# A change to a kernel

A Trainium2 kernel in raw Bass. Each change is traced through the code before it is run; then its result is given, and at the end why.

## The inputs

From the reference program:

~~~python
D_MODEL = 2048
BATCH = 1
SEQ = 256
DEPTH = 1
DEC_BATCH = 8
DEC_SEQ = 4
PAST_LEN = 1024
PAGE_SIZE = 128
ATTN_WIDTH = D_MODEL // 2
SSM_WIDTH = D_MODEL - ATTN_WIDTH
HEAD_DIM = 64
N_HEADS = ATTN_WIDTH // HEAD_DIM
N_KV_HEADS = 4
Q_PER_KV = N_HEADS // N_KV_HEADS
KV_WIDTH = N_KV_HEADS * HEAD_DIM
WINDOW = 128
BLOCK = 128
SSM_GROUP = 16
N_SSM_GROUPS = SSM_WIDTH // SSM_GROUP
STATE_DIM = 64
D_FF = 4 * D_MODEL
PROJ_WIDTH = ATTN_WIDTH + 2 * KV_WIDTH + SSM_WIDTH
EPS = 1e-6
NEG_INF = -1e30
DT_MIN = 1e-3
DT_MAX = 1e-1
kernel_name = 'hymba_swa_sink_s5_step'
_drawn_inputs = setup_inputs
def setup_inputs(seed: int = 0) -> dict:
    key = jax.random.key(seed)
    ks = jax.random.split(key, 32)
    f32 = jnp.float32
    nrm = lambda k, shape, s: jax.random.normal(k, shape, f32) * s
    gain = lambda k, shape: 1.0 + 0.05 * jax.random.normal(k, shape, f32)
    L = DEPTH
    G, P, H = N_SSM_GROUPS, STATE_DIM, SSM_GROUP
    a_im_base = math.pi * jnp.arange(P, dtype=f32)
    return {
        'x_prompt': nrm(ks[0], (BATCH, SEQ, D_MODEL), 1.0),
        'x_sample': nrm(ks[1], (DEC_BATCH, DEC_SEQ, D_MODEL), 1.0),
        'cache_k': nrm(ks[2], (L, DEC_BATCH, WINDOW, N_KV_HEADS, HEAD_DIM), 1.0),
        'cache_v': nrm(ks[3], (L, DEC_BATCH, WINDOW, N_KV_HEADS, HEAD_DIM), 1.0),
        'state_ssm_re': nrm(ks[4], (L, DEC_BATCH, G, P), 0.3),
        'state_ssm_im': nrm(ks[5], (L, DEC_BATCH, G, P), 0.3),
        'attn_norm_g': gain(ks[6], (L, D_MODEL)),
        'w_in': nrm(ks[7], (L, D_MODEL, PROJ_WIDTH), D_MODEL ** -0.5),
        'q_norm_g': gain(ks[8], (L, HEAD_DIM)),
        'k_norm_g': gain(ks[9], (L, HEAD_DIM)),
        'attn_sinks': nrm(ks[10], (L, N_HEADS), 1.0),
        'ssm_A_re': -0.5 + 0.01 * jax.random.normal(ks[11], (L, G, P), f32),
        'ssm_A_im': a_im_base + 0.01 * jax.random.normal(ks[12], (L, G, P), f32),
        'ssm_log_dt': jax.random.uniform(ks[13], (L, G), f32, math.log(DT_MIN), math.log(DT_MAX)),
        'ssm_B_re': nrm(ks[14], (L, G, P, H), (2 * H) ** -0.5),
        'ssm_B_im': nrm(ks[15], (L, G, P, H), (2 * H) ** -0.5),
        'ssm_C_re': nrm(ks[16], (L, G, H, P), (2 * P) ** -0.5),
        'ssm_C_im': nrm(ks[17], (L, G, H, P), (2 * P) ** -0.5),
        'ssm_D': nrm(ks[18], (L, SSM_WIDTH), 1.0),
        'w_glu': nrm(ks[19], (L, SSM_WIDTH, SSM_WIDTH), SSM_WIDTH ** -0.5),
        'b_glu': nrm(ks[20], (L, SSM_WIDTH), 0.01),
        'attn_out_g': gain(ks[21], (L, ATTN_WIDTH)),
        'ssm_out_g': gain(ks[22], (L, SSM_WIDTH)),
        'w_out': nrm(ks[23], (L, D_MODEL, D_MODEL), D_MODEL ** -0.5),
        'mlp_norm_g': gain(ks[24], (L, D_MODEL)),
        'w_mlp_up': nrm(ks[25], (L, D_MODEL, D_FF), D_MODEL ** -0.5),
        'w_mlp_down': nrm(ks[26], (L, D_FF, D_MODEL), D_FF ** -0.5),
    }
def setup_inputs(seed=0):
    import zlib
    import numpy as np
    out = dict(_drawn_inputs(seed))
    spreads = {}
    factors = {'q_norm_g': 2.949, 'ssm_A_re': 18.937, 'b_glu': 24.761}
    for name, (base, spread) in spreads.items():
        noise = np.random.default_rng([zlib.crc32(name.encode()), seed]).standard_normal(out[name].shape)
        drawn = base * np.exp(spread * noise) if base else spread * noise
        out[name] = __import__('jax').numpy.asarray(drawn.astype(out[name].dtype))
    for name, factor in factors.items():
        out[name] = (out[name] * factor).astype(out[name].dtype)
    return out
~~~

## The kernel

This version passes the check below. Parts that the changes do not touch are left out, as marked.

~~~python
from contextlib import ExitStack
import concourse.bass as bass
import numpy as np
from concourse import mybir
F32 = mybir.dt.float32
F32R = mybir.dt.float32r
ALU = mybir.AluOpType
ACT = mybir.ActivationFunctionType
AX = mybir.AxisListType
D_MODEL, SEQ, DEC_BATCH, DEC_SEQ = 2048, 256, 8, 4
ATTN_WIDTH = SSM_WIDTH = D_MODEL // 2
HEAD_DIM, N_KV_HEADS, Q_PER_KV, WINDOW = 64, 4, 4, 128
# ... lines 13 to 18 left out
P = 128
SAMPLE = DEC_BATCH * DEC_SEQ
TOK = SEQ + SAMPLE
KT = D_MODEL // P
QT = ATTN_WIDTH // P
PAIRS = N_GROUPS // 2
CHUNK = 16
NCHUNK = SEQ // CHUNK
MASKED = -1e30
STEP_K, STEP_N = 2, 512
# ... lines 29 to 31 left out
GROUP_STEPS = KT // STEP_K
HALF_STEPS = GROUP_STEPS // 2
S_U0, S_KV, S_U1, S_Q0, S_Q1 = 0, 8, 16, 24, 32
S_WA = 40
S_GLU = S_WA + 4 * HALF_STEPS
S_WS = S_GLU + 2 * HALF_STEPS
S_MLP = S_WS + 4 * HALF_STEPS
# ... lines 39 to 54 stand in the diff
UNIT = {name: i for i, (name, _) in enumerate(UNITS)}
N_UNITS = len(UNITS)
STEPS_AT_END = {"g_u0": S_KV, "g_kv": S_U1, "g_u1": S_Q0, "g_q0": S_Q1, "g_q1": S_WA}
for _g in range(4):
    STEPS_AT_END[f"wa{_g}"] = S_WA + HALF_STEPS * (_g + 1)
    STEPS_AT_END[f"ws{_g}"] = S_WS + HALF_STEPS * (_g + 1)
    STEPS_AT_END[f"up{_g}"] = S_MLP + GROUP_STEPS * (_g + 1)
    if _g < 2:
        STEPS_AT_END[f"glu{_g}"] = S_GLU + HALF_STEPS * (_g + 1)
def steps_at_end(unit):
    if unit < N_UNITS:
# ... lines 66 to 72 stand in the diff
SMALL = {}
def _small_columns():
    at = 0
    for name, width in (("g_in", KT), ("g_mlp", KT), ("g_attn", QT), ("g_ssm", QT), ("d_skip", QT),
                        ("b_glu", QT), ("g_q", 1), ("g_k", 1), ("sink_rows", 2),
                        ("sinks", N_HEADS), ("a_re", PAIRS), ("a_im", PAIRS), ("log_dt", PAIRS),
                        ("h0", 2 * PAIRS * DEC_BATCH), ("eps", 1)):
        SMALL[name] = slice(at, at + width)
        at += width
    return at
N_SMALL = _small_columns()
CONST = {"ident": slice(0, 128), "ones": slice(128, 256), "head_mean": slice(256, 384),
# ... lines 85 to 90 stand in the diff
    with ctx:
        place = [16512]
        def sb(name, cols, dt=F32, at=None):
# ... lines 94 to 98 left out
        def sem(name):
            return ctx.enter_context(nc.semaphore(name))
        T4 = OUTS * TOK
        w_raw, _ = sb("w_raw", SLOTS * STEP_COLS)
        w_hi, _ = sb("w_hi", SLOTS * STEP_COLS, F32R)
        w_lo, _ = sb("w_lo", SLOTS * STEP_COLS, F32R)
        h_t, _ = sb("h_t", KT * TOK)
# ... lines 106 to 109 left out
        kv_t, _ = sb("kv_t", T4)
        v_tok, _ = sb("v_tok", 3 * KV_WIDTH)
        c_w, at_c = sb("c_w", 2 * PAIRS * 32)
        b_w, at_bw = sb("b_w", 2 * QT * P)
        powers, _ = sb("powers", 3 * PAIRS * CHUNK)
        t_1, at_t1 = sb("t_1", 2 * 16 * CHUNK)
        t_2, _ = sb("t_2", 2 * 16 * CHUNK)
        sq, at_sq = sb("sq", T4)
        au, _ = sb("au", T4)
        small, _ = sb("small", N_SMALL)
        const, _ = sb("const", N_CONST)
        r_b, _ = sb("r_b", TOK)
        ssq, _ = sb("ssq", TOK)
        stat, _ = sb("stat", 49)
        last_0, _ = sb("last_0", 2 * 16 * 9)
        x_g, _ = sb("x_g", KT * TOK, at=at_b)
        x_sq, _ = sb("x_sq", KT * TOK, at=at_b + 4 * KT * TOK)
        b_nat, _ = sb("b_nat", 2 * 1024, at=at_q)
        b_bar, _ = sb("b_bar", 2 * 1024, at=at_c)
        states, _ = sb("states", 2 * 16 * TOK, at=at_b)
        v_cache, _ = sb("v_cache", DEC_BATCH * KV_WIDTH, at=at_bw)
        a_hi_end = at_a + 4 * QT * 2 * TOK
        k_cache, _ = sb("k_cache", 2 * DEC_BATCH * WINDOW, at=at_a)
        s_samp, _ = sb("s_samp", 4 * 160, at=at_a + 8192)
        pt_samp, _ = sb("pt_samp", 512, at=at_a + 8192 + 2560)
        pt_new, _ = sb("pt_new", 512, at=at_a + 8192 + 2560 + 2048)
        at_bias = at_a + 8192 + 2560 + 2048 + 2048
        sample_bias, _ = sb("sample_bias", 4 * SAMPLE_KEYS, at=at_bias)
        samp_o, _ = sb("samp_o", 2 * P, at=at_bias + 2560)
        q_blk, _ = sb("q_blk", 2 * DEC_BATCH * 32, at=a_hi_end + 6144 + 6144)
        disc, _ = sb("disc", 14 * PAIRS, at=at_sq)
        ssq_part, _ = sb("ssq_part", TOK, at=at_t1)
        last_1, _ = sb("last_1", 2 * 16 * 9, at=at_bw)
        s_head, _ = sb("s_head", 4 * 384, at=a_hi_end)
        pt_head, _ = sb("pt_head", 2 * 4 * 384, at=a_hi_end + 6144)
        t_b, _ = sb("t_b", 2 * T4, at=at_q)
        s_relu, _ = sb("s_relu", 2 * T4, at=at_u)
# ... lines 147 to 153 left out
        a4 = mov_a[:, :].rearrange("p (k h t) -> p k h t", h=2, t=TOK)
# ... lines 155 to 159 left out
        kv3 = kv_t[:, :].rearrange("p (k t) -> p k t", t=TOK)
# ... lines 161 to 168 left out
        sq3 = sq[:, :].rearrange("p (k t) -> p k t", t=TOK)
        au3 = au[:, :].rearrange("p (k t) -> p k t", t=TOK)
# ... lines 171 to 174 left out
        ss3 = s_samp[:, :].rearrange("p (b s) -> p b s", b=4)
        pts = pt_samp[:, :].rearrange("p (g n h c) -> p g n h c", g=2, n=DEC_BATCH, h=2)
        ptn = pt_new[:, :].rearrange("p (g n h c) -> p g n h c", g=2, n=DEC_BATCH, h=2)
        sh3 = s_head[:, :].rearrange("p (b s) -> p b s", b=4)
# ... lines 179 to 196 left out
        def banks(unit, n=OUTS, cols=TOK):
# ... lines 198 to 202 left out
        const_loaded = sem("const_loaded")
# ... lines 204 to 212 left out
        psum_full = sem("psum_full")
        evacuated = [sem("evacuated_even"), sem("evacuated_odd")]
        dve_done = sem("dve_done")
# ... lines 216 to 219 left out
        x_lo = sem("x_lo")
        x_squared = sem("x_squared")
        x_summed = sem("x_summed")
# ... lines 223 to 226 left out
        bbar_ready = sem("bbar_ready")
        powers_ready = sem("powers_ready")
        c_ready = sem("c_ready")
        squared = sem("squared")
        rsqrt_ready = sem("rsqrt_ready")
        k_ready = sem("k_ready")
        q_ready = sem("q_ready")
        qblk_ready = sem("qblk_ready")
# ... lines 235 to 240 stand in the diff
        mix_gained = sem("mix_gained")
        mix_hi = sem("mix_hi")
        mix_lo = sem("mix_lo")
# ... lines 244 to 257 left out
        last_copied = sem("last_copied")
        q_blk_zero = sem("q_blk_zero")
        block = ctx.enter_context(nc.Block())
        def unit_free(pe, unit, past=0):
            if unit >= 2:
                pe.wait_ge(evacuated[unit % 2], past * 4 + evacuations(unit - 2))
        def unit_full(eng, unit, past=0):
            steps = steps_at_end(unit)
            if steps is None:
                eng.wait_ge(psum_full, small_units(unit))
            else:
                eng.wait_ge(step_used, past * BLOCK_STEPS + steps)
        def unit_read(eng, unit, past=0):
            eng.wait_ge(evacuated[unit % 2], past * 4 + evacuations(unit))
        @block.sync
        def _(sp):
# ... lines 274 to 277 left out
            sp.dma_start(small[:, :], ins["small"][:, :]).then_inc(small_loaded, 16)
# ... lines 279 to 285 left out
            sp.dma_start(const[:, :], ins["const"][:, :]).then_inc(const_loaded, 16)
# ... lines 287 to 313 left out
            for half, kept in enumerate((last_0, last_1)):
                sp.wait_ge(last_copied, half + 1)
# ... lines 316 to 322 left out
        def _(act):
            def hi_part(n, past=0):
                act.wait_ge(raw_loaded[n % SLOTS], past * (16 * BLOCK_STEPS // SLOTS) + (n // SLOTS + 1) * 16)
                if n >= SLOTS:
                    act.wait_ge(step_used, past * BLOCK_STEPS + n - SLOTS + 1)
                nc.scalar.activation(hi3[:, n % SLOTS, :], raw3[:, n % SLOTS, :], ACT.Copy) \
                    .then_inc(hi_split, 1)
            def hi_parts(steps, past=0):
                for n in steps:
                    hi_part(n, past)
            act.wait_ge(small_loaded, 16)
            nc.scalar.activation(disc3[:, DT, :], small[:, SMALL["log_dt"]], ACT.Exp).then_inc(disc_fun, 1)
            act.wait_ge(disc_arg, 1)
            nc.scalar.activation(disc3[:, MAG, :], disc3[:, AR, :], ACT.Exp).then_inc(disc_fun, 1)
            nc.scalar.activation(disc[:, SIN * PAIRS:(COS + 1) * PAIRS],
                                 disc[:, TH * PAIRS:(TC + 1) * PAIRS], ACT.Sin).then_inc(disc_fun, 1)
            for k in range(4):
                act.wait_ge(x_gained, k + 1)
                nc.scalar.activation(a4[:, 4 * k:4 * k + 4, 0, :], xg3[:, 4 * k:4 * k + 4, :], ACT.Copy) \
                    .then_inc(x_hi, 1)
                hi_part(k)
            nc.scalar.activation(x_sq[:, :], h_t[:, :], ACT.Square).then_inc(x_squared, 1)
            def root(unit, mean):
# ... lines 346 to 377 stand in the diff
            u = UNIT["kv_aux"]
            head_scale(u, sq3[:, 0:2, :], 2)
            b0 = 4 * (u % 2)
            nc.scalar.activation(v_tok[:, 0:512], psum[:, b0 + 2, 0:512], ACT.Copy).then_inc(evacuated[u % 2], 1)
            nc.scalar.activation(v_tok[0:SAMPLE, 512:768], psum[0:SAMPLE, b0 + 3, 0:256], ACT.Copy) \
                .then_inc(evacuated[u % 2], 1)
            unit_read(act, u)
            nc.scalar.activation(sq3[:, 0:2, :], sq3[:, 0:2, :], ACT.Exp, scale=-0.5).then_inc(rsqrt_ready, 1)
            hi_parts(range(28, 36))
# ... lines 387 to 400 stand in the diff
                    for b in range(4):
                        nc.scalar.activation(ss3[:, b, :], ss3[:, b, :], ACT.Exp, bias=stat[:, 36 + b:37 + b],
                                             accum_out=stat[:, 40 + b:41 + b])
                    nc.scalar.activation(stat[:, 44:48], stat[:, 44:48], ACT.Exp).then_inc(exp_ready, 1)
                    return
                for blk, cols in ((0, slice(0, 128)), (1, slice(128, 384))):
                    for b in range(4):
                        nc.scalar.activation(sh3[:, b, cols], sh3[:, b, cols], ACT.Exp,
# ... lines 409 to 414 stand in the diff
                if i >= 2 and i % 2 == 0:
                    unit_full(act, UNIT["pv0"])
                nc.scalar.activation(pt4[:, i % 2, :, :], banks(u, 4, 384), ACT.Copy) \
                    .then_inc(evacuated[u % 2], 1)
            def mix_parts(m, dst):
                act.wait_ge(mix_raw, m + 1)
                if m:
                    act.wait_ge(mix_summed, m)
                nc.scalar.activation(sq3, au3, ACT.Square).then_inc(mix_squared, 1)
                act.wait_ge(mix_gained, m + 1)
# ... lines 425 to 433 stand in the diff
            nc.scalar.activation(pt_samp[:, :], psum[:, b0, 0:512], ACT.Copy).then_inc(evacuated[u % 2], 1)
# ... lines 435 to 448 stand in the diff
            root(UNIT["rms_a"], 1.0 / ATTN_WIDTH)
            hi_parts(range(48, 56))
            unit_read(act, UNIT["y0"])
# ... lines 452 to 473 left out
            def h_parts(g):
                act.wait_ge(added, 4 + g + 1)
                act.wait_ge(h_summed, g) if g else act.wait_ge(mix_summed, 4)
                nc.scalar.activation(sq3, h3[:, 4 * g:4 * g + 4, :], ACT.Square).then_inc(h_squared, 1)
                act.wait_ge(h_gained, g + 1)
                nc.scalar.activation(a4[:, 4 * g:4 * g + 4, 0, :], au3, ACT.Copy).then_inc(h_hi, 1)
# ... lines 480 to 486 left out
            def relu_part(g, past=0, before=0):
                act.wait_ge(hid_ready, past * 4 + (before + g + 1))
# ... lines 489 to 504 left out
        def _(dve):
            own = [0]
            def link(ins_):
                own[0] += 1
                ins_.then_inc(dve_done, 1)
            def linked():
                dve.wait_ge(dve_done, own[0])
            def lo_part(n, past=0):
                if n in POOL_SPLITS:
                    return
                dve.wait_ge(hi_split, past * BLOCK_STEPS + n + 1)
# ... lines 516 to 518 left out
            def lo_parts(steps, past=0):
                for n in steps:
                    lo_part(n, past)
# ... lines 522 to 573 left out
            def lo_x(k):
                dve.wait_ge(x_hi, k + 1)
                tt(a4[:, 4 * k:4 * k + 4, 1, :], xg3[:, 4 * k:4 * k + 4, :],
                   a4[:, 4 * k:4 * k + 4, 0, :].bitcast(F32), ALU.subtract).then_inc(x_lo, 1)
# ... lines 578 to 584 left out
            nc.vector.tensor_reduce(ssq[:, :], xsq3.rearrange("p k t -> p t k"), AX.X, ALU.add).then_inc(x_summed, 1)
            lo_parts(range(4, 12))
            roots = [0]
            def one_over_root(unit):
                unit_read(dve, unit)
                roots[0] += 1
                nc.vector.reciprocal(r_b[:, :], r_b[:, :]).then_inc(r_ready, 1)
                dve.wait_ge(r_ready, roots[0])
            def project_out(name, dst):
                u = UNIT[name]
                unit_full(dve, u)
# ... lines 596 to 607 stand in the diff
                    tt(dst, dst, t2[:, ::-1, :, :], ALU.add).then_inc(scanned, 1)
                    return
                link(tt(dst, dst, t2[:, ::-1, :, :], ALU.add))
                linked()
# ... lines 612 to 624 left out
            def scan_inside(half, steps):
                re, im = by_pair(16 * half, NCHUNK)
                for s in steps:
                    multiply_add(prompt[:, :, :, :, s], re, im, prompt[:, :, :, :, s - 1], t1v, t2v)
            def scan_across(half, chunks):
                js = slice(16 * half, 16 * half + 16)
                re = pw4[:, 0, js, :].unsqueeze(1).to_broadcast([P, 2, 16, CHUNK])
                im = pw4[:, 1:3, js, :]
                for c in chunks:
                    carry = prompt[:, :, :, c - 1, CHUNK - 1].unsqueeze(3).to_broadcast([P, 2, 16, CHUNK])
                    multiply_add(prompt[:, :, :, c, :], re, im, carry, t1v, t2v, final=c == NCHUNK - 1)
            def states_there(half):
                unit_read(dve, UNIT[f"bu{half}_6"])
# ... lines 638 to 656 stand in the diff
                                               stat[:, 48:49], buf, ALU.mult, ALU.mult).then_inc(q_ready, 1)
            dve.wait_ge(q_blk_zero, 1)
            dve.wait_ge(q_ready, 2)
# ... lines 660 to 666 left out
            def y_out(half):
                u = UNIT[f"y{half}"]
                unit_full(dve, u)
                for o in range(4):
                    q = 4 * half + o
                    at = SMALL["d_skip"].start + q
                    done = nc.vector.scalar_tensor_tensor(u3[:, q, :], u3[:, q, :], small[:, at:at + 1],
                                                          banks(u)[:, o, :], ALU.mult, ALU.add)
                done.then_inc(evacuated[u % 2], 1)
            delta = const[:, CONST["delta"]]
            def soft_max(i):
                u = UNIT[f"sc{i}"]
                unit_full(dve, u)
                for b in range(4):
                    t, half = 2 * i + b // 2, b % 2
                    head = (2 * (t // 4) + half) * Q_PER_KV + t % 4
                    biased = nc.vector.scalar_tensor_tensor(sh3[:, b, :], delta, SLOPES[head],
                                                            banks(u, 4, 384)[:, b, :], ALU.mult, ALU.add)
                biased.then_inc(evacuated[u % 2], 1)
                unit_read(dve, u)
                link(nc.vector.tensor_reduce(stat[:, 0:4], sh3[:, :, 0:128], AX.X, ALU.max))
                link(nc.vector.tensor_reduce(stat[:, 4:8], sh3[:, :, 128:384], AX.X, ALU.max))
                linked()
                m = stat[:, 0:8].rearrange("p (k b) -> p k b", k=2)
                at = SMALL["sinks"].start + 4 * i
                sink = small[:, at:at + 4].unsqueeze(1).to_broadcast([P, 2, 4])
                link(tt(m, m, sink, ALU.max))
                linked()
                link(nc.vector.tensor_scalar(stat[:, 8:16], stat[:, 0:8], -1.0, None, ALU.mult))
# ... lines 696 to 713 stand in the diff
                dve.wait_ge(bias_loaded, 16)
                bias = sample_bias[:, :].rearrange("p (b s) -> p b s", b=4)
                tt(ss3, banks(u, 4, SAMPLE_KEYS), bias, ALU.add).then_inc(evacuated[u % 2], 1)
                unit_read(dve, u)
# ... lines 718 to 720 left out
                m = stat[:, 32:36].rearrange("p (g b) -> p g b", g=2)
                link(tt(m, m, sink, ALU.max))
                linked()
                link(nc.vector.tensor_scalar(stat[:, 36:40], stat[:, 32:36], -1.0, None, ALU.mult))
# ... lines 725 to 740 stand in the diff
                if m % 2 == 0:
                    nc.vector.tensor_reduce(ssq[:, :], sq3.rearrange("p k t -> p t k"), AX.X, ALU.add) \
# ... lines 743 to 748 left out
            def mix_lo_part(m, dst, hi):
                dve.wait_ge(mix_hi, m + 1)
                dve.wait_ge(mix_gained, m + 1)
                tt(dst, au3, hi.bitcast(F32), ALU.subtract).then_inc(mix_lo, 1)
            def attention_out(g):
# ... lines 754 to 757 left out
                nc.vector.tensor_copy(au3[:, :, 0:SEQ], banks(u, 4, SEQ)).then_inc(evacuated[u % 2], 1)
                unit_read(dve, UNIT["spv"])
                nc.vector.tensor_copy(au3[:, :, SEQ:TOK].rearrange("p r (n i) -> p r n i", i=DEC_SEQ),
                                      so3[:, g, :].rearrange("p (n r i) -> p r n i", r=Q_PER_KV, i=DEC_SEQ)) \
# ... lines 762 to 790 stand in the diff
                if m >= 2:
                    dve.wait_ge(added, m - 1)
                tt(tb4[:, m % 2, :, :], banks(u), over_tiles(r_b[:, :], OUTS), ALU.mult) \
# ... lines 794 to 805 stand in the diff
                dve.wait_ge(g_hi, m + 1)
                tt(a4[:, 8 + 4 * m:12 + 4 * m, 1, :], u3[:, 4 * m:4 * m + 4, :],
                   a4[:, 8 + 4 * m:12 + 4 * m, 0, :].bitcast(F32), ALU.subtract).then_inc(g_lo, 1)
            for m in range(2):
# ... lines 810 to 812 left out
                tt(au3, u3[:, 4 * m:4 * m + 4, :], tb4[:, m, :, :], ALU.mult).then_inc(mix_raw, 1)
# ... lines 814 to 845 left out
            def up_out(unit, g, past=0, split_before=0):
                unit_full(dve, unit, past)
                if g >= 2:
                    dve.wait_ge(hid_lo, past * 4 + (split_before + g - 1))
# ... lines 850 to 854 left out
            def down_out(g, past=0):
                unit = N_UNITS + g
                unit_full(dve, unit, past)
                dve.wait_ge(added, past * 4 + (8 + g - 1))
# ... lines 859 to 878 left out
        def _(pool):
            own = [0]
            def link(ins_):
                own[0] += 1
                ins_.then_inc(pool_done, 1)
            def linked():
                pool.wait_ge(pool_done, own[0])
# ... lines 886 to 896 left out
            tt(bbar4[:, 1, :, :], bbar4[:, 1, :, :], bnat4[:, 0, :, :], ALU.add).then_inc(bbar_ready, 1)
# ... lines 898 to 901 left out
            pool.wait_ge(x_lo, 4)
            n = 1
            while n < CHUNK:
# ... lines 905 to 917 left out
                if 2 * n == CHUNK:
                    minus_im.then_inc(powers_ready, 1)
# ... lines 920 to 923 left out
            def lo_parts(steps):
                for n in steps:
                    pool.wait_ge(hi_split, n + 1)
                    tt(lo3[:, n % SLOTS, :], raw3[:, n % SLOTS, :], hi3[:, n % SLOTS, :].bitcast(F32),
                       ALU.subtract).then_inc(lo_split[n % SLOTS], 1)
            def copy_last(half):
                pool.wait_ge(scanned, half + 1)
                if half:
                    unit_full(pool, UNIT["spv"])
                for r in range(2):
                    copied = nc.gpsimd.tensor_copy(last4[half][:, r, :, :], st4[:, r, :, SEQ - 1:TOK:DEC_SEQ])
                copied.then_inc(last_copied, 1)
# ... lines 936 to 942 left out
            lo_parts(range(S_WA, S_WA + SLOTS))
            copy_last(0)
            for g in range(4):
# ... lines 946 to 954 stand in the diff
                pool.wait_ge(hid_hi, past * 4 + (split_before + g + 1))
                tt(b4[:, 4 * g:4 * g + 4, 1, :], sr4[:, g % 2, :, :], b4[:, 4 * g:4 * g + 4, 0, :].bitcast(F32),
# ... lines 957 to 965 left out
                add_group(g, N_UNITS + g, g % 2, N_BLOCKS - 1)
        @block.tensor
# ... lines 968 to 976 stand in the diff
                        k = STEP_K * i + kk
                        if ready:
                            ready(k)
                        for o in range(OUTS):
                            out = banks(unit)[:, o, :]
                            w_h = hi4[:, n % SLOTS, kk, o * P:(o + 1) * P]
                            w_l = lo4[:, n % SLOTS, kk, o * P:(o + 1) * P]
                            x_h, x_l = mov[:, tile0 + k, 0, :], mov[:, tile0 + k, 1, :]
                            mm(out, w_h, x_h, start=k == 0, stop=False)
                            mm(out, w_h, x_l, start=False, stop=False)
                            last_mm = mm(out, w_l, x_h, start=False, stop=k == n_steps * STEP_K - 1)
                    last_mm.then_inc(step_used, 1)
            def parts_ready(signal, before=0):
                def ready(k):
                    if k % 4 == 0:
                        pe.wait_ge(signal, before + k // 4 + 1)
                return ready
            def sum_over_features(unit, signal, count):
# ... lines 995 to 1003 stand in the diff
                        j = 16 * half + 2 * k + jj
                        rows = slice(32 * (j % 4), 32 * (j % 4) + 32)
                        for r in range(2):
                            done = mm(banks(u)[:, 2 * jj + r, :], bw4[rows, r, j // 4, :], u3[rows, j // 4, :])
                    done.then_inc(psum_full, 1)
            def project_states(half):
                u = UNIT[f"y{half}"]
                unit_free(pe, u)
                pe.wait_ge(scanned, half + 1)
                pe.wait_ge(c_ready, 1)
                for o in range(4):
                    for jj in range(4):
                        j = 16 * half + 4 * o + jj
                        out = psum[32 * jj:32 * jj + 32, 4 * (u % 2) + o, 0:TOK]
                        for r in range(2):
                            done = mm(out, c4[:, r, j, :], st4[:, r, j % 16, :], start=r == 0, stop=r == 1)
                done.then_inc(psum_full, 1)
            def head_means(name, squares, n):
                u = UNIT[name]
                unit_free(pe, u)
                for k in range(n):
                    done = mm(banks(u)[:, k, :], head_mean, squares[:, k, :])
                return done
            def scores(i):
                u = UNIT[f"sc{i}"]
                unit_free(pe, u)
                for b in range(4):
                    t, rows = 2 * i + b // 2, slice(64 * (b % 2), 64 * (b % 2) + 64)
                    out = banks(u, 4, 384)[:, b, :]
                    mm(out[:, 0:128], q3[rows, t, 0:128], kv3[rows, t // 4, 0:128])
                    done = mm(out[:, 128:384], q3[rows, t, 128:256], kv3[rows, t // 4, 0:256])
                done.then_inc(psum_full, 1)
            def turn_probs(i, n_softmax):
                u = UNIT[f"pt{i}"]
                unit_free(pe, u)
                pe.wait_ge(probs_ready, n_softmax)
                for b in range(4):
                    for k in range(3):
                        cols = slice(128 * k, 128 * k + 128)
                        done = nc.tensor.transpose(banks(u, 4, 384)[:, b, cols], sh3[:, b, cols], ident)
                done.then_inc(psum_full, 1)
            def attend(g):
                u = UNIT[f"pv{g}"]
                unit_free(pe, u)
                unit_read(pe, UNIT[f"pt{2 * g}"])
                unit_read(pe, UNIT[f"pt{2 * g + 1}"])
                for r in range(4):
                    for half in range(2):
                        rows = slice(64 * half, 64 * half + 64)
                        cols = slice(64 * (2 * g + half), 64 * (2 * g + half) + 64)
                        probs = pt4[:, r // 2, 2 * (r % 2) + half, :]
                        out = psum[rows, 4 * (u % 2) + r, 0:SEQ]
                        mm(out[:, 0:128], v3[:, 0, cols], probs[:, 0:128])
# ... lines 1057 to 1063 stand in the diff
            unit_free(pe, u)
            pe.wait_ge(bbar_ready, 1)
            for r in range(2):
                for q in range(QT):
                    turned = nc.tensor.transpose(
# ... lines 1069 to 1077 stand in the diff
            b0 = 4 * (UNIT["kv_aux"] % 2)
            for g in range(2):
                for t in range(2):
                    nc.tensor.transpose(psum[:, b0 + 2, t * KV_WIDTH + g * P:t * KV_WIDTH + (g + 1) * P],
                                        kv3[:, 2 + g, t * P:(t + 1) * P], ident)
                turned = nc.tensor.transpose(psum[0:SAMPLE, b0 + 3, g * P:(g + 1) * P],
# ... lines 1084 to 1095 stand in the diff
            u = UNIT["ssc"]
            unit_free(pe, u)
            pe.wait_ge(qblk_ready, 1)
            pe.wait_ge(kc_loaded, 16)
            for g in range(2):
                for n in range(DEC_BATCH):
                    out = psum[32 * (n % 4):32 * (n % 4) + 32, 4 * (u % 2) + 2 * g + n // 4, :]
# ... lines 1103 to 1112 stand in the diff
            for b in range(4):
                nc.tensor.transpose(psum[:, 4 * (u % 2), b * P:(b + 1) * P], ss3[:, b, 0:WINDOW], ident)
                turned = nc.tensor.transpose(psum[0:SAMPLE, 4 * (u % 2) + 1, b * P:(b + 1) * P],
# ... lines 1116 to 1121 stand in the diff
            pe.wait_ge(vc_loaded, 16)
            for g in range(2):
                for half in range(2):
                    cols = slice(64 * (2 * g + half), 64 * (2 * g + half) + 64)
                    out = psum[64 * half:64 * half + 64, 4 * (u % 2) + g, 0:P]
                    mm(out, v3[0:SAMPLE, 2, cols], ptn[0:SAMPLE, g, :, half, :], stop=False)
                    for n in range(DEC_BATCH):
# ... lines 1129 to 1136 stand in the diff
            attend(1)
            gemm(UNIT["wa0"], S_WA, HALF_STEPS, a4, 0, ready=parts_ready(mix_lo))
            sum_over_features(UNIT["rms_a"], mix_summed, 2)
# ... lines 1140 to 1148 left out
            for g in range(2):
                gemm(UNIT[f"up{g}"], S_MLP + GROUP_STEPS * g, GROUP_STEPS, a4, 0,
                     ready=parts_ready(h_lo) if g == 0 else None)
# ... lines 1152 to 1154 left out
            def block_groups(kind, b):
                first, unit, mov = (4, N_UNITS, b4) if kind == "down" else (8, N_UNITS + 4, a4)
                for g in range(4):
                    def ready(k, g=g):
# ... lines 1159 to 1174 left out
def _lay_out(x):
# ... lines 1176 to 1191 left out
    for g in range(4):
        cols = slice(g * STEP_N, (g + 1) * STEP_N)
# ... lines 1194 to 1204 left out
    small = np.zeros((P, N_SMALL), f)
# ... lines 1206 to 1246 left out
    own = np.where(j <= i, -(i - j), MASKED)
    before = np.where(j >= i, -(i + P - j), MASKED)
# ... lines 1249 to 1252 left out
    for n4, half, r, i, g, nb in np.ndindex(4, 2, Q_PER_KV, DEC_SEQ, 2, 2):
# ... lines 1254 to 1283 left out
~~~

## The check

Each version is built for the chip and then run in the instruction-level simulator with its race detector on. The run must end, and the outputs must be finite and agree with the reference within bounds. A version can fail by a data race, a semaphore race, a deadlock, NaN or inf, wrong values, a read of memory that it has not written, or a refusal by the build. The simulator fills memory that was never written with NaN and refuses most reads of bytes that still belong to an earlier tile.

## Change 1, to the kernel above

~~~diff
--- before.py
+++ after.py
@@ -39,16 +39,15 @@
 N_BLOCKS = 4
 BLOCK_STEPS = 8 * GROUP_STEPS
 N_STEPS = S_MLP + N_BLOCKS * BLOCK_STEPS
-POOL_SPLITS = range(S_U1, S_WA + 16)
+POOL_SPLITS = range(12, S_WA + 16)
 UNITS = (
-    [("g_u0", 1), ("rms_x", 1), ("b_turn", 1), ("g_kv", 1)]
-    + [(f"bu0_{k}", 1) for k in range(8)]
-    + [("g_u1", 1), ("kv_aux", 3), ("g_q0", 1), ("g_q1", 1), ("qn0", 1), ("qn1", 1), ("y0", 1),
-       ("sc0", 1), ("ssc", 1)]
-    + [(f"bu1_{k}", 1) for k in range(8)]
-    + [("pt0", 1), ("sc1", 1), ("spt", 2), ("pt1", 1), ("spv", 1), ("pv0", 1), ("sc2", 1),
-       ("pt2", 1), ("sc3", 1), ("pt3", 1), ("pv1", 1),
-       ("wa0", 1), ("rms_a", 1), ("wa1", 1), ("wa2", 1), ("wa3", 1), ("y1", 1),
+    [("g_u0", 1), ("rms_x", 1), ("none", 0), ("b_turn", 1), ("g_kv", 1), ("bu0_0", 1)]
+    + [x for k in range(1, 8) for x in (("none", 0), (f"bu0_{k}", 1))]
+    + [("g_u1", 1), ("kv_aux", 3), ("g_q0", 1), ("g_q1", 1), ("qn0", 1), ("qn1", 1),
+       ("sc0", 1), ("ssc", 1), ("y0", 1), ("bu1_0", 1), ("bu1_1", 1), ("pt0", 1), ("sc1", 1),
+       ("bu1_2", 1), ("bu1_3", 1), ("spt", 2), ("pt1", 1), ("bu1_4", 1), ("bu1_5", 1),
+       ("sc2", 1), ("bu1_6", 1), ("bu1_7", 1), ("pv0", 1), ("spv", 1), ("pt2", 1), ("sc3", 1), ("pt3", 1),
+       ("pv1", 1), ("wa0", 1), ("rms_a", 1), ("wa1", 1), ("wa2", 1), ("wa3", 1), ("y1", 1),
        ("glu0", 1), ("glu1", 1), ("ws0", 1), ("rms_s", 1), ("ws1", 1), ("ws2", 1), ("ws3", 1),
        ("up0", 1), ("up1", 1), ("rms_h", 1), ("up2", 1), ("up3", 1)]
 )
@@ -66,7 +65,7 @@
         return STEPS_AT_END.get(UNITS[unit][0])
     return S_MLP + GROUP_STEPS * (4 + unit - N_UNITS + 1)
 def small_units(unit):
-    return sum(name not in STEPS_AT_END for name, _ in UNITS[:unit + 1])
+    return sum(name not in STEPS_AT_END and name != "none" for name, _ in UNITS[:unit + 1])
 def evacuations(unit):
     return sum(n for _, n in UNITS[unit % 2:unit + 1:2]) + len(
         range(N_UNITS + (unit - N_UNITS) % 2, unit + 1, 2))
@@ -85,6 +84,7 @@
          "delta": slice(384, 768)}
 N_CONST = 768
 SAMPLE_KEYS = WINDOW + SAMPLE
+ACROSS_BEFORE_Q1 = 11
 SLOPES = [2.0 ** (-8.0 * (h + 1) / N_HEADS) for h in range(N_HEADS)]
 def build_program(nc, ins, outs):
     ctx = ExitStack()
@@ -235,6 +235,7 @@
         scanned = sem("scanned")
         max_ready = sem("max_ready")
         exp_ready = sem("exp_ready")
+        sum_inverted = sem("sum_inverted")
         probs_ready = sem("probs_ready")
         mix_raw = sem("mix_raw")
         mix_squared = sem("mix_squared")
@@ -346,32 +347,31 @@
                 unit_full(act, unit)
                 nc.scalar.activation(r_b[:, :], banks(unit, 1)[:, 0, :], ACT.Sqrt, bias=eps, scale=mean) \
                     .then_inc(evacuated[unit % 2], 1)
-            hi_parts(range(4, 12))
-            act.wait_ge(const_loaded, 16)
+            hi_parts(range(4, 10))
             root(UNIT["rms_x"], 1.0 / D_MODEL)
             u = UNIT["b_turn"]
             unit_full(act, u)
             nc.scalar.activation(b_w[:, :].rearrange("p (b n) -> p b n", b=4), banks(u, 4, 512), ACT.Copy) \
                 .then_inc(evacuated[u % 2], 1)
-            hi_parts(range(12, 20))
-            def bu_out(half):
-                if half:
-                    unit_full(act, UNIT["y0"])
-                    act.wait_ge(last_copied, 1)
-                for k in range(8):
+            hi_parts(range(10, 14))
+            def bu_out(half, ks):
+                for k in ks:
                     u = UNIT[f"bu{half}_{k}"]
                     unit_full(act, u)
                     nc.scalar.activation(st4[:, :, 2 * k:2 * k + 2, :].rearrange("p r j t -> p j r t"),
                                          banks(u).rearrange("p (j r) t -> p j r t", r=2), ACT.Copy) \
                         .then_inc(evacuated[u % 2], 1)
+            act.wait_ge(powers_ready, 1)
+            act.wait_ge(x_summed, 1)
+            for k in range(6):
+                bu_out(0, [k])
+                hi_part(14 + k)
+            bu_out(0, [6, 7])
             unit_read(act, UNIT["g_kv"])
-            act.wait_ge(bbar_ready, 1)
-            act.wait_ge(powers_ready, 1)
             nc.scalar.activation(sq3[:, 0:2, :], kv3[:, 0:2, :], ACT.Square).then_inc(squared, 1)
-            bu_out(0)
+            hi_parts(range(20, 28))
             act.wait_ge(c_loaded, 16)
             nc.scalar.mul(c4[:, 1, :, :], c4[:, 1, :, :], -1.0).then_inc(c_ready, 1)
-            hi_parts(range(20, 28))
             def head_scale(unit, dst, n):
                 unit_full(act, unit)
                 nc.scalar.activation(dst, banks(unit, n), ACT.Ln, bias=eps).then_inc(evacuated[unit % 2], 1)
@@ -387,14 +387,16 @@
             unit_read(act, UNIT["g_q0"])
             act.wait_ge(k_ready, 1)
             nc.scalar.activation(sq3, q3[:, 0:4, :], ACT.Square).then_inc(squared, 1)
-            hi_parts(range(36, 44))
+            hi_parts(range(36, 40))
+            head_scale(UNIT["qn0"], sq3, 4)
+            unit_read(act, UNIT["qn0"])
+            nc.scalar.activation(sq3, sq3, ACT.Exp, scale=-0.5).then_inc(rsqrt_ready, 1)
+            hi_parts(range(40, 44))
             unit_read(act, UNIT["g_q1"])
             nc.scalar.activation(au3, q3[:, 4:8, :], ACT.Square).then_inc(squared, 1)
-            for u, buf in ((UNIT["qn0"], sq3), (UNIT["qn1"], au3)):
-                head_scale(u, buf, 4)
-            for u, buf in ((UNIT["qn0"], sq3), (UNIT["qn1"], au3)):
-                unit_read(act, u)
-                nc.scalar.activation(buf, buf, ACT.Exp, scale=-0.5).then_inc(rsqrt_ready, 1)
+            head_scale(UNIT["qn1"], au3, 4)
+            unit_read(act, UNIT["qn1"])
+            nc.scalar.activation(au3, au3, ACT.Exp, scale=-0.5).then_inc(rsqrt_ready, 1)
             def exps(i):
                 act.wait_ge(max_ready, i + 1)
                 if i == 1:
@@ -409,6 +411,20 @@
                                              bias=stat[:, 8 + 4 * blk + b:9 + 4 * blk + b],
                                              accum_out=stat[:, 16 + 4 * blk + b:17 + 4 * blk + b])
                 nc.scalar.activation(stat[:, 24:32], stat[:, 24:32], ACT.Exp).then_inc(exp_ready, 1)
+            def soft_scale(n_softmax):
+                act.wait_ge(sum_inverted, n_softmax + 1)
+                if n_softmax == 1:
+                    for b in range(4):
+                        scaled = nc.scalar.activation(ss3[:, b, :], ss3[:, b, :], ACT.Copy,
+                                                      scale=stat[:, 40 + b:41 + b])
+                    scaled.then_inc(probs_ready, 1)
+                    return
+                for blk, cols in ((0, slice(0, 128)), (1, slice(128, 384))):
+                    for b in range(4):
+                        at = 16 + 4 * blk + b
+                        scaled = nc.scalar.activation(sh3[:, b, cols], sh3[:, b, cols], ACT.Copy,
+                                                      scale=stat[:, at:at + 1])
+                scaled.then_inc(probs_ready, 1)
             def pt_out(i):
                 u = UNIT[f"pt{i}"]
                 unit_full(act, u)
@@ -425,9 +441,15 @@
                 nc.scalar.activation(dst, au3, ACT.Copy).then_inc(mix_hi, 1)
             exps(0)
             exps(1)
-            bu_out(1)
+            soft_scale(0)
+            soft_scale(1)
+            unit_full(act, UNIT["y0"])
+            act.wait_ge(last_copied, 1)
+            bu_out(1, range(0, 2))
             pt_out(0)
             exps(2)
+            bu_out(1, range(2, 4))
+            soft_scale(2)
             u = UNIT["spt"]
             unit_full(act, u)
             b0 = 4 * (u % 2)
@@ -435,14 +457,18 @@
             nc.scalar.activation(pt_new[0:SAMPLE, :], psum[0:SAMPLE, b0 + 1, 0:512], ACT.Copy) \
                 .then_inc(evacuated[u % 2], 1)
             pt_out(1)
+            bu_out(1, range(4, 6))
+            exps(3)
+            bu_out(1, range(6, 8))
+            soft_scale(3)
             u = UNIT["spv"]
             unit_full(act, u)
             nc.scalar.activation(so3, psum[:, 4 * (u % 2):4 * (u % 2) + 2, 0:P], ACT.Copy) \
                 .then_inc(evacuated[u % 2], 1)
-            exps(3)
             mix_parts(0, a4[:, 0:4, 0, :])
             pt_out(2)
             exps(4)
+            soft_scale(4)
             pt_out(3)
             mix_parts(1, a4[:, 4:8, 0, :])
             hi_parts(range(44, 48))
@@ -596,12 +622,10 @@
                 tt(dst, banks(u), over_tiles(r_b[:, :], OUTS), ALU.mult).then_inc(evacuated[u % 2], 1)
             one_over_root(UNIT["rms_x"])
             project_out("g_u0", u3[:, 0:4, :])
-            lo_parts(range(12, 20))
-            project_out("g_kv", kv3)
             def multiply_add(dst, re, im, src, t1, t2, final=False):
                 link(tt(t1, re, src, ALU.mult))
                 link(tt(t2, im, src, ALU.mult))
-                linked()
+                dve.wait_ge(dve_done, own[0] - 1)
                 link(tt(dst, dst, t1, ALU.add))
                 linked()
                 if final:
@@ -638,19 +662,20 @@
                 unit_read(dve, UNIT[f"bu{half}_7"])
             dve.wait_ge(powers_ready, 1)
             states_there(0)
+            project_out("g_kv", kv3)
             scan_sample(0)
-            scan_inside(0, range(1, 5))
+            scan_inside(0, range(1, 10))
             project_out("g_u1", u3[:, 4:8, :])
-            scan_inside(0, range(5, 9))
             dve.wait_ge(rsqrt_ready, 1)
             nc.vector.scalar_tensor_tensor(kv3[:, 0:2, :], kv3[:, 0:2, :], small[:, SMALL["g_k"]],
                                            sq3[:, 0:2, :], ALU.mult, ALU.mult).then_inc(k_ready, 1)
-            scan_inside(0, range(9, 16))
+            link(nc.vector.tensor_scalar(stat[:, 48:49], small[:, SMALL["g_q"]], HEAD_DIM ** -0.5, None, ALU.mult))
+            scan_inside(0, range(10, 16))
+            scan_across(0, range(1, 4))
             project_out("g_q0", q3[:, 0:4, :])
-            scan_across(0, range(1, 9))
+            scan_across(0, range(4, ACROSS_BEFORE_Q1))
             project_out("g_q1", q3[:, 4:8, :])
-            link(nc.vector.tensor_scalar(stat[:, 48:49], small[:, SMALL["g_q"]], HEAD_DIM ** -0.5, None, ALU.mult))
-            scan_across(0, range(9, 16))
+            scan_across(0, range(ACROSS_BEFORE_Q1, CHUNK))
             for m, buf in ((0, sq3), (1, au3)):
                 dve.wait_ge(rsqrt_ready, 2 + m)
                 nc.vector.scalar_tensor_tensor(q3[:, 4 * m:4 * m + 4, :], q3[:, 4 * m:4 * m + 4, :],
@@ -696,18 +721,11 @@
                 linked()
                 tt(stat[:, 24:32].rearrange("p (k b) -> p k b", k=2), sink,
                    stat[:, 8:16].rearrange("p (k b) -> p k b", k=2), ALU.add).then_inc(max_ready, 1)
-            def soft_scale(i, n_softmax):
+            def invert_sum(n_softmax):
                 dve.wait_ge(exp_ready, n_softmax)
                 link(tt(stat[:, 16:24], stat[:, 16:24], stat[:, 24:32], ALU.add))
                 linked()
-                link(nc.vector.reciprocal(stat[:, 16:24], stat[:, 16:24]))
-                linked()
-                for blk, cols in ((0, slice(0, 128)), (1, slice(128, 384))):
-                    for b in range(4):
-                        at = 16 + 4 * blk + b
-                        scaled = nc.vector.tensor_scalar(sh3[:, b, cols], sh3[:, b, cols], stat[:, at:at + 1],
-                                                         None, ALU.mult)
-                scaled.then_inc(probs_ready, 1)
+                nc.vector.reciprocal(stat[:, 16:24], stat[:, 16:24]).then_inc(sum_inverted, 1)
             def sample_max():
                 u = UNIT["ssc"]
                 unit_full(dve, u)
@@ -725,16 +743,11 @@
                 linked()
                 tt(stat[:, 44:48].rearrange("p (g b) -> p g b", g=2), sink,
                    stat[:, 36:40].rearrange("p (g b) -> p g b", g=2), ALU.add).then_inc(max_ready, 1)
-            def sample_scale():
+            def invert_sample_sum():
                 dve.wait_ge(exp_ready, 2)
                 link(tt(stat[:, 40:44], stat[:, 40:44], stat[:, 44:48], ALU.add))
                 linked()
-                link(nc.vector.reciprocal(stat[:, 40:44], stat[:, 40:44]))
-                linked()
-                for b in range(4):
-                    scaled = nc.vector.tensor_scalar(ss3[:, b, :], ss3[:, b, :], stat[:, 40 + b:41 + b], None,
-                                                     ALU.mult)
-                scaled.then_inc(probs_ready, 1)
+                nc.vector.reciprocal(stat[:, 40:44], stat[:, 40:44]).then_inc(sum_inverted, 1)
             def mix_gain(m, name):
                 dve.wait_ge(mix_squared, m + 1)
                 tt(au3, au3, gain(name, slice(4 * (m % 2), 4 * (m % 2) + 4)), ALU.mult).then_inc(mix_gained, 1)
@@ -762,29 +775,33 @@
                     .then_inc(mix_raw, 1)
                 mix_gain(g, "g_attn")
                 mix_lo_part(g, a4[:, 4 * g:4 * g + 4, 1, :], a4[:, 4 * g:4 * g + 4, 0, :])
-            y_out(0)
+            done = [0]
+            def scan_more(n):
+                for k in range(done[0], min(done[0] + n, 2 * (CHUNK - 1))):
+                    if k < CHUNK - 1:
+                        scan_inside(1, [k + 1])
+                    else:
+                        scan_across(1, [k - CHUNK + 2])
+                done[0] += n
             soft_max(0)
             sample_max()
-            soft_scale(0, 1)
-            sample_scale()
+            y_out(0)
+            invert_sum(1)
+            invert_sample_sum()
+            soft_max(1)
+            invert_sum(3)
+            soft_max(2)
+            invert_sum(4)
             states_there(1)
             scan_sample(1)
-            scan_inside(1, range(1, 3))
-            soft_max(1)
-            scan_inside(1, range(3, 5))
-            soft_scale(1, 3)
-            scan_inside(1, range(5, 7))
-            soft_max(2)
-            scan_inside(1, range(7, 9))
-            soft_scale(2, 4)
             attention_out(0)
-            scan_inside(1, range(9, 11))
+            scan_more(1)
             soft_max(3)
-            scan_inside(1, range(11, 13))
-            soft_scale(3, 5)
-            scan_inside(1, range(13, 16))
+            scan_more(2)
+            invert_sum(5)
+            scan_more(4)
             attention_out(1)
-            scan_across(1, range(1, 5))
+            scan_more(2)
             def scale_out(name, m):
                 u = UNIT[name]
                 unit_full(dve, u)
@@ -794,12 +811,13 @@
                     .then_inc(evacuated[u % 2], 1)
             one_over_root(UNIT["rms_a"])
             scale_out("wa0", 0)
-            scan_across(1, range(5, 8))
+            scan_more(4)
             scale_out("wa1", 1)
-            scan_across(1, range(8, 11))
+            scan_more(4)
             scale_out("wa2", 2)
-            scan_across(1, range(11, 16))
+            scan_more(4)
             scale_out("wa3", 3)
+            scan_more(30)
             lo_parts(range(56, 60))
             y_out(1)
             for m in range(2):
@@ -946,9 +964,8 @@
                 n = S_WA + SLOTS + 4 * g
                 if g < 3:
                     lo_parts(range(n, n + 4))
-                if g == 3:
-                    copy_last(1)
                 add_group(g, UNIT[f"wa{g}"], g % 2)
+            copy_last(1)
             for g in range(4):
                 add_group(g, UNIT[f"ws{g}"], g % 2)
             def relu_lo(g, past=0, split_before=0):
@@ -968,9 +985,11 @@
         def _(pe):
             def mm(out, lhs_t, rhs, start=True, stop=True):
                 return nc.tensor.matmul(out, lhs_t, rhs, start=start, stop=stop)
-            def gemm(unit, first_step, n_steps, mov, tile0, past=0, past_units=0, ready=None):
-                unit_free(pe, unit, past_units)
-                for i in range(n_steps):
+            def gemm(unit, first_step, n_steps, mov, tile0, past=0, past_units=0, ready=None, part=None):
+                part = part or range(n_steps)
+                if part.start == 0:
+                    unit_free(pe, unit, past_units)
+                for i in part:
                     n = first_step + i
                     pe.wait_ge(lo_split[n % SLOTS], past * (BLOCK_STEPS // SLOTS) + (n // SLOTS + 1))
                     for kk in range(STEP_K):
@@ -995,9 +1014,10 @@
                 unit_free(pe, unit)
                 pe.wait_ge(signal, count)
                 mm(banks(unit, 1)[:, 0, :], ones, ssq[:, :]).then_inc(psum_full, 1)
-            def project_pairs(half):
+            def project_pairs(half, ks):
+                unit_read(pe, UNIT["b_turn"])
                 unit_read(pe, UNIT[f"g_u{half}"])
-                for k in range(8):
+                for k in ks:
                     u = UNIT[f"bu{half}_{k}"]
                     unit_free(pe, u)
                     for jj in range(2):
@@ -1057,7 +1077,7 @@
                         mm(out[:, 128:256], v3[:, 0, cols], probs[:, 128:256], stop=False)
                         done = mm(out[:, 128:256], v3[:, 1, cols], probs[:, 256:384], start=False)
                 done.then_inc(psum_full, 1)
-            gemm(UNIT["g_u0"], S_U0, GROUP_STEPS, a4, 0, ready=parts_ready(x_lo))
+            gemm(UNIT["g_u0"], S_U0, GROUP_STEPS, a4, 0, ready=parts_ready(x_lo), part=range(6))
             pe.wait_ge(const_loaded, 16)
             sum_over_features(UNIT["rms_x"], x_summed, 1)
             u = UNIT["b_turn"]
@@ -1069,9 +1089,12 @@
                         banks(u, 4, 512)[:, 2 * r + q // 4, (q % 4) * P:(q % 4 + 1) * P],
                         bbar4[:, r, 4 * q:4 * q + 4, :].rearrange("p j c -> p (j c)"), ident)
             turned.then_inc(psum_full, 1)
-            gemm(UNIT["g_kv"], S_KV, GROUP_STEPS, a4, 0)
-            unit_read(pe, UNIT["b_turn"])
-            project_pairs(0)
+            gemm(UNIT["g_u0"], S_U0, GROUP_STEPS, a4, 0, part=range(6, GROUP_STEPS))
+            gemm(UNIT["g_kv"], S_KV, GROUP_STEPS, a4, 0, part=range(2))
+            for k in range(6):
+                project_pairs(0, [k])
+                gemm(UNIT["g_kv"], S_KV, GROUP_STEPS, a4, 0, part=range(k + 2, k + 3))
+            project_pairs(0, [6, 7])
             gemm(UNIT["g_u1"], S_U1, GROUP_STEPS, a4, 0)
             pe.wait_ge(squared, 1)
             head_means("kv_aux", sq3, 2)
@@ -1084,12 +1107,12 @@
                                              kv3[:, 2 + g, SEQ:TOK], ident)
             turned.then_inc(psum_full, 1)
             gemm(UNIT["g_q0"], S_Q0, GROUP_STEPS, a4, 0)
-            gemm(UNIT["g_q1"], S_Q1, GROUP_STEPS, a4, 0)
+            gemm(UNIT["g_q1"], S_Q1, GROUP_STEPS, a4, 0, part=range(4))
             pe.wait_ge(squared, 2)
             head_means("qn0", sq3, 4).then_inc(psum_full, 1)
+            gemm(UNIT["g_q1"], S_Q1, GROUP_STEPS, a4, 0, part=range(4, GROUP_STEPS))
             pe.wait_ge(squared, 3)
             head_means("qn1", au3, 4).then_inc(psum_full, 1)
-            project_states(0)
             pe.wait_ge(k_ready, 1)
             pe.wait_ge(q_ready, 1)
             scores(0)
@@ -1103,10 +1126,11 @@
                     mm(out[:, 0:WINDOW], qb4[:, g, n, :], kc4[:, g, n, :])
                     done = mm(out[:, WINDOW:WINDOW + SAMPLE], qb4[:, g, n, :], kv3[:, g, SEQ:TOK])
             done.then_inc(psum_full, 1)
-            project_pairs(1)
+            project_states(0)
+            project_pairs(1, range(0, 2))
             turn_probs(0, 1)
-            pe.wait_ge(q_ready, 2)
             scores(1)
+            project_pairs(1, range(2, 4))
             u = UNIT["spt"]
             unit_free(pe, u)
             pe.wait_ge(probs_ready, 2)
@@ -1116,6 +1140,11 @@
                                              ss3[:, b, WINDOW:WINDOW + SAMPLE], ident)
             turned.then_inc(psum_full, 1)
             turn_probs(1, 3)
+            project_pairs(1, range(4, 6))
+            pe.wait_ge(q_ready, 2)
+            scores(2)
+            project_pairs(1, range(6, 8))
+            attend(0)
             u = UNIT["spv"]
             unit_free(pe, u)
             unit_read(pe, UNIT["spt"])
@@ -1129,8 +1158,6 @@
                         done = mm(out[:, 16 * n:16 * n + 16], vc3[:, n, cols], pts[:, g, n, half, :],
                                   start=False, stop=n == DEC_BATCH - 1)
             done.then_inc(psum_full, 1)
-            attend(0)
-            scores(2)
             turn_probs(2, 4)
             scores(3)
             turn_probs(3, 5)
~~~

### Trace

1. Diff in order.
- POOL_SPLITS starts at 12. UNITS gains eight `none` entries and reorders sc, y0, bu1, pv0 and spv; `small_units` skips `none`.
- New semaphore `sum_inverted`.
- ACT: the `const_loaded` wait goes, `hi_parts` is regrouped, `bu_out` is split, a new `soft_scale` writes sh3/ss3.
- DVE: the dve_done wait in `multiply_add` drops by one, g_kv moves behind `states_there(0)`, the scan is spread by `scan_more`, scaling leaves DVE.
- Pool: `copy_last(1)` follows all four wa adds.
- PE: `gemm` gains `part`; g_u0, g_kv and g_q1 are cut; the order changes; `q_ready` 2 moves.

2. Numbering. g_u0 0, rms_x 1, none 2, b_turn 3, g_kv 4, bu0_k 5+2k (5 to 19), g_u1 20, kv_aux 21, g_q0 22, g_q1 23, qn0 24, qn1 25, sc0 26, ssc 27, y0 28, bu1_0/1 29/30, pt0 31, sc1 32, bu1_2/3 33/34, spt 35, pt1 36, bu1_4/5 37/38, sc2 39, bu1_6/7 40/41, pv0 42, spv 43, pt2 44, sc3 45, pt3 46, pv1 47, wa0 48. PE issues small units in this order, so psum_full counts match. `none` adds 0 evacuations, so bu0_1 (7) waits for those through 5. wa0 was 40 and is 48: later parities stand.

3. Do cut gemms share banks with what runs inside them? g_u0 is in banks 0-3, rms_x and b_turn in 4-7. g_kv is in 0-3, all bu0 in 4-7. g_q1 is in 4-7, qn0 in 0-3. By the Trainium skill's page on PSUM, a starting matmul clears bits only in its own bank, so the open sums survive.

4. g_u0's second part has no `ready`. The first covers k=0..11, so waits x_lo 1, 2, 3; steps 6 and 7 read k=12..15, which need x_lo 4. Is that ordered? PE has met `x_summed` 1, incremented by DVE's reduce, and step 6 needs lo_split of `lo_part(6)`, issued after it. The lo_x calls are in left-out lines 578-584 ahead of the reduce; no printed later line calls lo_x. VectorE is strict FIFO per the skill's TensorE page, and the increment fires on completion. Covered.

5. Startup cycle? The Pool ranges (S_WA+SLOTS+12 = S_WA+16) give SLOTS=4, so hi_part(n) needs step_used n-3. hi 9 needs 6; PE's first part gives 6. root and b_turn follow, then steps 6 and 7 release hi 10 and 11 (7, 8). g_kv waits for g_u0's evacuation; DVE reaches that after lo 11, whose hi needed 8. Steps 8 and 9 give 10, enough for hi 13. Loop trip k=0: step 10 gives 11, hi 14 needs 11; k=3: 14 and 14; k=5: 16 and hi 19 needs 16. No cycle.

6. Who splits lo 12 to 15? DVE skips them. Pool's first calls are in left-out lines and cannot be read; that they follow POOL_SPLITS stays unverified. Slot 0's lo_split passes from DVE's n=8 to Pool's n=12; hi 12 needs step_used 9, hence step 8 after its lo_split, so the increments are ordered.

7. `states` shares bytes with x_g and x_sq. bu_out now waits `powers_ready` (Pool, past x_lo 4) and `x_summed`: both DVE readers are done. disc under sq is protected by powers_ready and by b_turn, which PE fills after bbar_ready. ACT's eps is in `small`, so losing const_loaded is harmless; PE keeps that wait.

8. g_kv evacuation now follows bu0_7. ACT evacuates bu0_6/7 before `unit_read(act, g_kv)`, so no circle. g_u1 (20) waits for it. hi 27 needs 24, which g_u1 provides; hi 35 needs 32, from g_q0; hi 39 needs 36, from four g_q1 steps; hi 43 needs 40 from the rest.

9. `multiply_add`: own[0]-1 is t1's increment. t1 and t2 increments come from one FIFO engine, so t2 cannot supply the value first. Could adding into dst disturb the running t2 product? Inside, src is s-1; across, it is chunk c-1; dst is s or c. Disjoint. `linked()` before the second add covers t2. scan_sample is left out. stat[:,48] is linked and drained by later scans.

10. sc1 drops the q_ready 2 wait: t is 2 and 3, in the first four tiles, covered by q_ready 1. sc2 reads t=4, 5 after q_ready 2.

11. soft_scale: DVE increments sum_inverted in order prompt 0, sample, 1, 2, 3; ACT waits 1 to 5 likewise. ACT reads its own Exp result after exp_ready then DVE then sum_inverted, so the same-engine read is ordered. SBUF [P,1] scale is an ACTIVATE operand per the skill's ScalarE page; on Copy specifically the Trainium skill does not say, though nothing printed excludes it. sh3 is single: soft_max(1) writes it after sc1 full, which PE issues after pt0's transposes. Same for pt1/sc2 and pt2/sc3.

12. Middle cycle? bu1_3 needs sc1 evacuated; DVE does that without ACT's `bu_out(1, range(2, 4))`. exps(2) needs max_ready 3, from that soft_max. pt1 needs probs_ready 3, from soft_scale(2). sc2 needs bu1_4; bu1_7 needs sc2, evacuated by DVE. pv0 needs bu1_6, spv needs bu1_7, pt2 needs pv0 through attention_out(0), which waits spv; ACT copies spv before mix_parts(0). pt3 needs probs_ready 5, after invert_sum(5). All move.

13. Reuse. mov_a's first 18432 bytes hold k_cache to samp_o; mix 0 writes bytes 0 to 9216 after spv, so past ssc and spt; mix 1 writes after so3 was read. q_blk is under pt buffer 1, written after ssc. pt_out(2) waits pv0. bu_out(1) waits y0 and last_copied 1, which Pool gives after lo 43, whose hi precedes. SP's v_cache wait over b_w is left out.

14. scan_more: 1+2+4+2+4+4+4=21, then 21..29. k=0 gives inside 1, k=14 inside 15, k=15 across 1, k=29 across 15 with `final`, so scanned reaches 2. wa3's evacuation precedes it and Pool's copy_last(1) follows add_group(3): no circle. The copy still precedes later adds, hence b4's writers.

15. Forecast: no printed line gives a fault. The riskiest access is PE reading tiles 12 to 15 in g_u0's second part, closed by the x_summed wait and `lo_part(6)` in DVE's FIFO. Doubt remains over Pool's unseen split range and SP's unseen waits. A pass is expected.

Verdict before the run: it passes the check (chance of passing: 80 in 100).

### Result

The version failed with a data race.

~~~text
RaceCondition: Single-core race (core 0)
WRITE(mov_b_54) without proper synchronization with prior op READ(states_76) which is Pool instruction #84, but this WRITE is only synchronized with Pool instructions through #83.
Prior Instruction I-2860 :  PL TensorCopy wait:S[psum_full]>=31 out=[dt.float32@last_1_87_set:[[288, 128], [1, 144]]] in=[dt.float32@states_76_set+255:[[9216, 128], [288, 16], [4, 9]]] 
Current Instruction I-722 : ACT Activation wait:S[mix_gained]>=3 out=[dt.float32r@mov_b_54_set:[[9216, 128], [576, 4], [1, 288]]] in=[dt.float32@au_65_set:[[1152, 128], [1, 1152]], 0, 1, 0] func=ActivationFunctionType.Copy  update:S[mix_hi]++1
~~~

## Trying a fix

The message pairs Pool's first `copy_last(1)` copy, #84 (output `last_1`, wait psum_full 31, reading `states`), with ACT's write into `mov_b`, which waits mix_gained 3: `mix_parts` at m=2. Both buffers start at `at_b`. Before the change the copy preceded `add_group` 3. Now it follows, and needs `scanned` 2, which DVE gives in `scan_more(30)`, after `wa3`. ACT is ordered only through Pool #83, likely the last operation of `add_group` 3, so step 14 fails where it says the copy still precedes b4's writers. The moved `copy_last(1)` set this off. ACT must learn that the first copy is complete before its first `mov_b` write; `last_copied` 2 says that of both copies. A wait there keeps the new Pool order and rests on no left-out `added` wait. `mix_lo_part` follows through `mix_hi`; half 0 already has its `last_copied` 1 wait.

~~~diff
--- before.py
+++ after.py
@@ -439,4 +439,6 @@
                 nc.scalar.activation(sq3, au3, ACT.Square).then_inc(mix_squared, 1)
                 act.wait_ge(mix_gained, m + 1)
+                if m == 2:
+                    act.wait_ge(last_copied, 2)
                 nc.scalar.activation(dst, au3, ACT.Copy).then_inc(mix_hi, 1)
             exps(0)
~~~

`last_copied` reaches 2 only when Pool's second copy for half 1 completes, so ACT's first `mov_b` write, and its later ones, follow both reads. The new risk is a circle: the copy needs `scanned` 2, `spv` and four wa adds, and none of those needs mix 2, since DVE finishes the scan before `y_out(1)`. No count changes. A second race hidden later, behind left-out waits, remains the main doubt. Chance of passing: 82 in 100.

The patched version passed the check.

The patched version passed; it was not run on a chip. The patch cures the fault: ACT cannot write these bytes before both copies are complete. It keeps the change's order of adds and copy, and gives up the freedom of mix part 2's high part, and of what stands behind it in ACT's queue, to run before the copy. Putting `copy_last(1)` back before `add_group` 3 was not run. That #83 belongs to that add stays a guess, marked as likely in the try.

## Why change 1 failed

A completion count vouches only for Pool work issued before it; this follows from the code and the message. Before the change an `added` count of 4, likely waited for in left-out lines because `t_b` is reused, covered the copy, which stood in front of that add. The Trainium skill's architecture page says engines synchronise only through semaphores: a late Pool would copy overwritten states on a chip (not run).

The trace in hindsight. The sentence in step 14 assumed that the first writer of b4 waits for a ws add. The printed `mix_parts` waits only for `mix_raw`, `mix_summed` and `mix_gained`, and the `added` wait of 4 + g + 1 stands in `h_parts`, which comes later. The calls of mix part 2 and of the ws gemms are in left-out lines; the ws adds most likely take the results of gemms whose moving operand mix parts 2 and 3 build, and then they cannot be what orders mix part 2. The last add that could precede it is wa3's, the fourth, and the diff puts the copy after exactly that one. No printed ACT wait on `last_copied` of 2 exists before the patch. A left-out line could have held such a wait, so the printed code showed the risk and the run settled it; step 14 should have left the order unverified.

Step 7 checked the earlier tenants of `at_b` and step 13 other aliases, but neither asked who overwrites `states` after the last copy. Step 15 then ranked a closed risk first and left this access out. The unit numbers, the total of 21 in `scan_more` and the 18432 bytes recount correctly.

To carry over. When a compute instruction's read of an aliased buffer moves past an instruction whose increment other engines wait for, find the next writer of those bytes and check that a count it waits for, directly or through another engine, is still raised by that read or by a later compute instruction or drain on the same engine.
